# A change to a kernel

A Trainium2 kernel in Tile. Each change is traced through the code before it is run; then its result is given, and at the end why.

## The inputs

From the reference program:

~~~python
D_MODEL = 1024
BATCH = 1
SEQ = 256
DEPTH = 4
GRID_W = 64
CTX_LEN = 256
N_MIXERS = 3
ALPHA = (2 * DEPTH) ** 0.25
BETA = (8 * DEPTH) ** -0.25
LN_EPS = 1e-5
SCAN_BLOCK = 128
S5_GROUP = 16
S5_GROUPS = D_MODEL // S5_GROUP
S5_STATE = 64
ML_INNER = 2 * D_MODEL
ML_HEADS = 4
ML_HEAD_DIM = ML_INNER // ML_HEADS
ML_CONV = 3
CV_KERNEL = 31
FFN_HIDDEN = ((8 * D_MODEL // 3 + 255) // 256) * 256
FFN_CONV = 3
N_S5_LAYERS = (DEPTH + 2) // 3
N_ML_LAYERS = (DEPTH + 1) // 3
N_CV_LAYERS = DEPTH // 3
kernel_name = 'hybrid_s5_mlstm_conformer_prefix_trunk'
F32 = jnp.float32
~~~

The reference program's inputs, by name, type and shape:

~~~text
x: float32 [1, 256, 1024]
c: float32 [1, 1024]
ctx: float32 [1, 256, 1024]
c_ctx: float32 [1024]
mod_w: float32 [4, 1024, 6144]
mod_b: float32 [4, 6144]
post_ln_g: float32 [4, 2, 1024]
post_ln_b: float32 [4, 2, 1024]
ffn_w_gate: float32 [4, 1024, 2816]
ffn_w_up: float32 [4, 1024, 2816]
ffn_conv_w: float32 [4, 3, 3, 2816]
ffn_conv_b: float32 [4, 2816]
ffn_w_down: float32 [4, 2816, 1024]
s5_lambda_re: float32 [2, 2, 64, 64]
s5_lambda_im: float32 [2, 2, 64, 64]
s5_log_dt: float32 [2, 2, 64]
s5_b_re: float32 [2, 2, 64, 64, 16]
s5_b_im: float32 [2, 2, 64, 64, 16]
s5_c_re: float32 [2, 2, 64, 16, 64]
s5_c_im: float32 [2, 2, 64, 16, 64]
s5_d: float32 [2, 1024]
s5_w_glu: float32 [2, 1024, 2048]
s5_b_glu: float32 [2, 2048]
ml_w_up: float32 [1, 1024, 4096]
ml_conv_w: float32 [1, 3, 2048]
ml_conv_b: float32 [1, 2048]
ml_w_q: float32 [1, 2048, 2048]
ml_w_k: float32 [1, 2048, 2048]
ml_w_v: float32 [1, 2048, 2048]
ml_w_gates: float32 [1, 3, 2048, 16]
ml_b_gates: float32 [1, 16]
ml_gn_g: float32 [1, 2048]
ml_skip: float32 [1, 2048]
ml_w_down: float32 [1, 2048, 1024]
cv_w_in: float32 [1, 1024, 2048]
cv_b_in: float32 [1, 2048]
cv_dw_w: float32 [1, 31, 1024]
cv_dw_b: float32 [1, 1024]
cv_ln_g: float32 [1, 1024]
cv_ln_b: float32 [1, 1024]
cv_w_out: float32 [1, 1024, 1024]
cv_b_out: float32 [1, 1024]
~~~

## The kernel

This version passes the check below. Parts that the changes do not touch are left out, as marked.

~~~python
import math
from collections import deque
from contextlib import ExitStack
import numpy as np
import concourse.bass as bass
import concourse.tile as tile
from concourse import mybir
F32 = mybir.dt.float32
F32R = mybir.dt.float32r
AF = mybir.ActivationFunctionType
ALU = mybir.AluOpType
P = 128
D = 1024
DEPTH = 4
KD = D // P
FH = 2816
NF = FH // P
E = 2048
KE = E // P
NH = 4
HD = 512
G = 64
GS = 16
ALPHA = (2 * DEPTH) ** 0.25
EPS = 1e-5
NEG = -1e30
TWO_PI = 2.0 * math.pi
MAGIC = 12582912.0
# ... lines 29 to 31 left out
CTX, LAT = 0, 1
NB = 64 * 64
NH16 = 6
WHL = 5
W32 = 5
NF5 = 8
NKEEP = 3
PE_TAPS = (0, -2, 2, -4, 4, -6, 6)
POOL_TAPS = (-15, 15, -14, 14, -13, 13, -12, 12)
def rd(ap):
    return ap.bitcast(F32)
def view(ap, dims, off=0):
    return bass.AP(tensor=ap.tensor, offset=ap.offset + off, ap=[list(ap.ap[0])] + [list(d) for d in dims])
class Trunk:
    def __init__(self, ctx, tc, A, out):
        self.tc, self.nc, self.A, self.out = tc, tc.nc, A, out
        ep = lambda **k: ctx.enter_context(tc.tile_pool(**k))
        self.cp = ep(name="cp", bufs=1)
# ... lines 50 to 57 left out
        c = self.cp.tile([P, 560], F32, name="consts")
# ... lines 59 to 68 left out
        self.lncol = self.cp.tile([P, 2 * DEPTH, 2, KD], F32, name="lncol")
        nc.sync.dma_start(self.lncol, A["lncol"])
        self.mods = {}
        cc = self.cp.tile([P, KD, 2], F32, name="ccin")
        nc.sync.dma_start(cc, A["cc"])
        self.cs = self.cp.tile([P, KD, 32], F32, name="cs")
# ... lines 75 to 88 left out
    def fill(self, n=1):
        for _ in range(n):
            if self.fillers:
                self.fillers.popleft()()
    def drain(self):
        self.fill(len(self.fillers))
    def mm(self, name="mm"):
        return self.pm.tile([P, 512], F32, tag="mm", name=name)
    def acc(self, name="acc"):
        return self.pa.tile([P, 512], F32, tag="acc", name=name)
    def f5(self, name):
        return self.sp.tile([P, 512], F32, tag="f5", name=name, bufs=NF5)
    def slot(self, name, dt=F32):
        return self.hp.tile([P, 4096], dt, tag="h", name=name, bufs=NH16)
    def quarters(self, name, dt=F32R):
        st = {"n": 0}
        def get(_=None):
            i = st["n"] % 4
            if i == 0:
                st["t"] = self.slot(name, dt).rearrange("p (a n) -> p a n", a=4)
            st["n"] += 1
            q = st["t"][:, i]
            return q.rearrange("p (h n) -> p h n", h=2) if dt == F32R else q
        return get
    def zt(self, name):
        return self.zp.tile([P, D], F32, tag="z", name=name, bufs=4)
    def eng(self, n, rate_g=2.1, base_g=150.0, rate_v=1.04, base_v=70.0):
        v, g = self.load["V"] + n * rate_v + base_v, self.load["G"] + n * rate_g + base_g
        if v <= g:
            self.load["V"] = v
            return self.nc.vector
        self.load["G"] = g
        return self.nc.gpsimd
    def lo(self, out, src, hi, e=None):
        if e is None:
            e = self.lo_pat[self.lo_n % len(self.lo_pat)]
            self.lo_n += 1
        (self.nc.vector if e == "V" else self.nc.gpsimd).tensor_tensor(out=out, in0=src, in1=rd(hi), op=ALU.subtract)
    def split(self, src, hi, lo, e=None, he="A"):
        nc = self.nc
        if he == "A":
            nc.scalar.copy(hi, src)
        elif he == "V":
            nc.vector.tensor_copy(hi, src)
        else:
            nc.gpsimd.tensor_scalar(out=hi, in0=src, scalar1=1.0, scalar2=None, op0=ALU.mult)
        self.lo(lo, src, hi, e)
    def wraw(self, src, tag="w32", bufs=W32):
        w = self.wp.tile([P, 1024], F32, tag=tag, name=tag, bufs=bufs)
        dst = w if len(src.shape) == 2 else w.rearrange("p (k n) -> p k n", k=src.shape[1])
        self.last_w = self.nc.sync.dma_start(dst, src)
        return w
    def wload(self, src):
        w = self.wraw(src)
        hl = self.wp.tile([P, 2, 1024], F32R, tag="whl", name="whl", bufs=WHL)
        self.split(w, hl[:, 0], hl[:, 1])
        return hl
    def mm3(self, ps, wh, wl, xh, xl, first, last):
        mm = self.nc.tensor.matmul
        mm(ps, wh, xh, start=first, stop=False)
        mm(ps, wh, xl, start=False, stop=False)
        self.last_mm = mm(ps, wl, xh, start=False, stop=last)
    def dense(self, outs, X, spans):
        for a, b in spans:
            for ps, hls in outs:
                nk = len(X)
                kc = nk // len(hls)
                for k in range(nk):
                    w = hls[k // kc].rearrange("p h (k n) -> p h k n", k=kc)[:, :, k % kc]
                    x = X[k]
                    self.mm3(ps[:, a:b], w[:, 0], w[:, 1], x[:, 0, a:b], x[:, 1, a:b], k == 0, k == nk - 1)
# ... lines 160 to 178 left out
        def mms(t):
            ts = slice(t * P, (t + 1) * P)
            res = []
            for half in range(2):
                ps = self.acc(f"tl{t}")
                for k in range(nk):
                    w = hls[k][:, :, half * 512:(half + 1) * 512]
                    self.mm3(ps, X[k][:, 0, ts], X[k][:, 1, ts], w[:, 0], w[:, 1], k == 0, k == nk - 1)
                res.append(ps)
            return res
        return self.close(tts, mms, lambda t, r: [emit(t, half, r[half]) for half in range(2)], end)
    def close(self, tts, mms, emit, end, X=None):
        R, z, hdst, nxt = end
        if nxt and X is None:
            X = nxt["begin"]()
        pend, outs = None, []
# ... lines 195 to 216 left out
    def mod_units(self, l, order=(1, 0, 2, 4, 3, 5), ring=("w32", W32), late=False):
        nc, A = self.nc, self.A
        st = {}
        def begin():
            col = self.cp.tile([P, 6, KD, 2], F32, tag="mcol", name=f"mcol{l}", bufs=2)
            self.mods[l] = (col, self.dp.tile([4, D], F32, name=f"grow{l}"))
        def unit(v, k):
            if k == 0:
                mb = self.sp.tile([P, 256], F32, tag="mb", name="mb", bufs=1)
                nc.sync.dma_start(mb, A["modb"][l, v])
                st[v] = (mb, self.mm(f"mod{v}"))
            mb, ps = st[v]
            w = self.wraw(A["modw"][l, k * P:(k + 1) * P, v * D:(v + 1) * D], *ring)
            for q in range(4):
                nc.tensor.matmul(ps[32 * q:32 * q + 32, 0:256], self.cs[:, k, :], w[:, q * 256:(q + 1) * 256],
                                 start=(k == 0), stop=(k == KD - 1), skip_group_check=True)
        def finish(v):
            mb, ps = st.pop(v)
            col, grow = self.mods[l]
            r = self.sp.tile([P, 256], F32, tag="mrow", name=f"mrow{v}", bufs=1)
# ... lines 237 to 252 left out
    def ucols(self, l, sub, fold):
        nc = self.nc
        col, _ = self.mods[l]
# ... lines 256 to 258 left out
        ab = self.cp.tile([P, 2, KD, 2], F32, tag="ucol", name=f"ucol{l}{sub}", bufs=2)
# ... lines 260 to 265 left out
    def ut_pair(self, part, n, cols, X):
# ... lines 267 to 270 left out
        for k in range(KD):
# ... lines 272 to 274 left out
            u = self.sp.tile([P, 256], F32, tag="u2", name="u2", bufs=2)
# ... lines 276 to 284 left out
    def norm(self, dst, src, width, e="A"):
        nc = self.nc
        ns = (width + 511) // 512
        st = self.sp.tile([P, 2, 6], F32, tag="st", name="st", bufs=4)
        for i in range(ns):
            nc.vector.bn_stats(st[:, i, :], src[:, i * 512:(i + 1) * 512])
        mv = self.sp.tile([P, 4], F32, tag="mv", name="mv", bufs=4)
# ... lines 292 to 300 left out
    def rows(self, l, sub, tts):
        nc, A = self.nc, self.A
        blk = self.quarters("rows", F32)
        _, grow = self.mods[l]
        R = {}
# ... lines 306 to 317 left out
        hs = slice(half * 512, half * 512 + 512)
# ... lines 319 to 331 left out
    def post(self, R, z, t, dst):
        nc = self.nc
        if dst(t) is None:
            return
        e, q = (nc.vector, nc.sync) if self.final else (nc.gpsimd, nc.gpsimd)
        for half in range(2):
            hs = slice(half * 512, half * 512 + 512)
            hh = self.f5("hh")
            e.tensor_tensor(out=hh, in0=z[t][:, hs], in1=R["lng"][:, hs], op=ALU.mult)
            e.tensor_tensor(out=hh, in0=hh, in1=R["lnb"][:, hs], op=ALU.add)
            q.dma_start(dst(t)[:, hs], hh)
    def hdram(self, name):
        h = self.dp.tile([4, P, D], F32, name=name)
        return lambda t: h[t]
    def ffn(self, l, X, tts, hsrc, hdst, pool, nxt, mid=None):
# ... lines 347 to 351 left out
        cw = self.sp.tile([P, NF, 10], F32, tag="cw", name="cw", bufs=1)
# ... lines 353 to 371 left out
        def part(f0, f1, first, ts=tts, hook=None):
            def emit(t, half, ps):
                self.resid(R, z, hsrc, t, half, ps, first)
            self.natural([hid[f] for f in range(f0, f1)],
                         lambda half, k: A["fdn"][l, half, f0 + k:f0 + k + 2].rearrange("k p n -> p k n"), ts, emit, hook)
        def end(ts):
            part(12, 18, False, ts)
            return self.tail([hid[f] for f in range(18, 22)], lambda k: A["fdn"][l, :, 18 + k].rearrange("h p n -> p h n"), ts,
                             lambda t, half, ps: self.resid(R, z, hsrc, t, half, ps, False), (R, z, hdst, nxt))
        gu((0, 1), True)
        gu(range(2, 12))
        R = self.rows(l, 1, tts)
# ... lines 384 to 389 left out
        steps = deque(mid(z))
        def hook(n):
            for _ in range(min(n, len(steps))):
                steps.popleft()()
# ... lines 394 to 404 left out
        def tap(out, src, i):
            nc.vector.scalar_tensor_tensor(out=out, in0=src, scalar=w[:, i:i + 1], in1=out, op0=ALU.mult, op1=ALU.add)
# ... lines 407 to 423 left out
    def conformer(self, l, X, hsrc, hdst, pool, nxt):
        nc, A = self.nc, self.A
        V = nc.vector
        hact, dact, yact = self.quarters("hx"), self.quarters("dg"), self.quarters("cvy")
        cw = self.sp.tile([P, KD, 32], F32, tag="cw", name="cvw", bufs=1)
        nc.sync.dma_start(cw, A["cvdw"])
        cb = self.sp.tile([P, KD, 4], F32, tag="cb", name="cvb", bufs=1)
# ... lines 431 to 435 left out
        def span(o):
            return max(0, -o), 256 - max(0, o)
# ... lines 438 to 460 left out
            def prod(dst, o):
                a, b = span(o)
                nc.scalar.activation(s2(dst)[:, :, a:b], s2(hm)[:, :, a + o:b + o], AF.Copy, scale=cw[:, i, o + 15:o + 16])
# ... lines 464 to 499 left out
        Y = []
# ... lines 501 to 513 left out
    def finish(self, l, Y, src, tsrc, hsrc, hdst, nxt, bias=None):
        R = self.rows(l, 0, range(4))
        z = {t: self.zt(f"z{t}") for t in range(4)}
        self.natural(Y[:-4], src, range(4), lambda t, half, ps: self.resid(R, z, hsrc, t, half, ps, True, bias))
        X = self.tail(Y[-4:], tsrc, range(4), lambda t, half, ps: self.resid(R, z, hsrc, t, half, ps, False),
                      (R, z, hdst, nxt))
        return X, z
    def mlstm(self, l, X, hsrc, hdst, pool, nxt):
        nc, A = self.nc, self.A
        V = nc.vector
# ... lines 524 to 526 left out
        mc = self.sp.tile([P, KE, 6], F32, tag="cw", name="mlcol", bufs=1)
        nc.sync.dma_start(mc, A["mlcol"])
        bg = self.sp.tile([8, 2], F32, tag="bg", name="bg", bufs=1)
        nc.sync.dma_start(bg, A["mlbg"])
        dt = lambda n, *s: self.dp.tile([*s, P, 512], F32, name=n)
        xs, bs, vs, ss = dt("xs", KE), dt("bs", KE), dt("vs", NH, 4), dt("ss", NH, 4)
        us = self.dp.tile([KD, P, 2, 512], F32, name="us")
        for k in range(KD):
            nc.sync.dma_start(us[k], rd(X[k]))
        hc = self.sp.tile([P, KE, 2], F32, tag="hc", name="hc", bufs=1)
        V.tensor_scalar(out=hc, in0=mc[:, :, 4:6], scalar1=0.5, scalar2=None, op0=ALU.mult)
# ... lines 538 to 564 left out
        first = [True] * 4
        def gates(which, e, rhs_list, last):
            q = e % 4
            for j, r in enumerate(rhs_list):
                nc.tensor.matmul(gp[32 * q:32 * q + 16, :], wg[:, which, e, :], r, start=first[q],
                                 stop=last and j == len(rhs_list) - 1, skip_group_check=True)
                first[q] = False
# ... lines 572 to 647 left out
        def zunit(n=1):
            for _ in range(n):
                e = next(zn, None)
                if e is None:
                    return
                if not zst:
                    zst["t"] = self.slot("zz").rearrange("p (a n) -> p a n", a=8)
                pz = self.mm("pz")
                self.dense([(pz, [self.wload(A["mlup"][e, 1])])], X2, [(0, 512)])
                th = f5("th")
                nc.scalar.activation(th, pz, AF.Tanh, scale=0.5)
                V.scalar_tensor_tensor(out=zst["t"][:, e % 8], in0=th, scalar=1.0, in1=pz, op0=ALU.add, op1=ALU.mult)
        r8s = self.quarters("r8", F32)
        r8b = deque()
        def r8(name):
            if not r8b:
                q = r8s()
                r8b.extend([q[0:8, 0:512], q[0:8, 512:1024]])
            return r8b.popleft()
# ... lines 667 to 671 left out
        for fold, dst, j in ((self.foldi, gi, 0), (self.foldf, gf, 1)):
# ... lines 673 to 677 left out
        a8 = self.sp.tile([8, 512], F32, tag="a8", name="a8", bufs=1)
        V.tensor_scalar(out=t1, in0=gf, scalar1=-1.0, scalar2=None, op0=ALU.mult)
        V.tensor_tensor(out=t1, in0=t1, in1=gf, op=ALU.min)
        nc.scalar.activation(t2, t1, AF.Exp)
        nc.scalar.activation(t2, t2, AF.Ln, bias=1.0)
        V.tensor_scalar(out=t1, in0=gf, scalar1=0.0, scalar2=None, op0=ALU.min)
        V.tensor_tensor(out=lf, in0=t1, in1=t2, op=ALU.subtract)
        V.memset(t1, 1.0)
        def scan(out, d0, d1, init, op0, op1, bwd):
            if not bwd:
                V.tensor_tensor_scan(out=out, data0=d0, data1=d1, initial=init, op0=op0, op1=op1)
                return
            for a, b in ((0, 256), (256, 512)):
                ini = init if a == 0 else out[:, 0:1]
                rv = lambda x: view(x, [[-1, 256]], off=b - 1)
                V.tensor_tensor_scan(out=rv(out), data0=rv(d0), data1=rv(d1), initial=ini, op0=op0, op1=op1)
        Fb, gb = r8("Fb"), r8("gb")
        def both(dst, tmpb, d0, d1, init, op0, op1):
            scan(dst, d0, d1, init, op0, op1, False)
            scan(tmpb, d0, d1, init, op0, op1, True)
            V.tensor_scalar(out=dst, in0=dst, scalar1=self.dmask[:, 0:1], scalar2=None, op0=ALU.mult)
            V.scalar_tensor_tensor(out=dst, in0=tmpb, scalar=self.dmask[:, 1:2], in1=dst, op0=ALU.mult, op1=ALU.add)
        both(Fc, Fb, t1, lf, 0.0, ALU.mult, ALU.add)
        V.tensor_tensor(out=a8, in0=gi, in1=Fc, op=ALU.subtract)
        both(g8, gb, t1, a8, 0.0, ALU.mult, ALU.max)
        V.tensor_tensor(out=m8, in0=Fc, in1=g8, op=ALU.add)
        nc.scalar.activation(m8, m8, AF.Exp, scale=-1.0)
        V.tensor_scalar(out=g8, in0=g8, scalar1=-1.0, scalar2=None, op0=ALU.mult)
        gm = self.cp.tile([P, 4, 2, 8], F32, name="gm")
# ... lines 707 to 712 left out
        Y = []
        yact = self.quarters("Y")
        def stage_a(hd):
# ... lines 716 to 726 left out
            VV = []
            for s in range(4):
                v = f5("vr")
                nc.sync.dma_start(v, vs[hd, s])
                if s % 2 == 0:
                    v2 = self.wp.tile([P, 2, 1024], F32R, tag="whl", name="V", bufs=WHL)
# ... lines 733 to 736 left out
        def stage_w(hd, t, ab):
# ... lines 738 to 740 left out
            den = self.sp.tile([P, 8], F32, tag="den", name="den", bufs=3)
# ... lines 742 to 771 left out
            return pw
        def stage_t(t, pw, pt):
            for s in range(2 if t < 2 else 4):
                nc.tensor.transpose(pt[s][:, t * P:(t + 1) * P], pw[:, s * P:(s + 1) * P], self.ident)
        def stage_p(pt):
            PT = []
            pact = self.quarters("PT")
            for s in range(4):
                a = 0 if s < 2 else 256
                x = pact()
                self.split(pt[s][:, a:], x[:, 0, a:], x[:, 1, a:], e="V")
                PT.append(x)
            return PT
        def stage_v(t, PT, VV):
            nb = 2 if t < 2 else 4
            ts = slice(t * P, (t + 1) * P)
            ps = self.mm("pv")
            for s in range(nb):
                self.mm3(ps, PT[s][:, 0, ts], PT[s][:, 1, ts], VV[s][:, 0], VV[s][:, 1], s == 0, s == nb - 1)
            n = f5("hn")
            self.norm(n, ps, 512)
            return n
# ... lines 794 to 808 left out
        for hd in range(NH + 1):
# ... lines 810 to 822 left out
            if hd < NH:
                PT = stage_p(pt)
# ... lines 825 to 829 left out
    def s5_small(self, o, blk):
        nc, A = self.nc, self.A
        V = nc.vector
        S = [self.f5(f"s5s{i}").rearrange("p (a n) -> p a n", a=4) for i in range(3)]
        lre, dt, ang, mag = (S[0][:, i] for i in range(4))
        t1, t2, nr, rr = (S[1][:, i] for i in range(4))
        sn, cs_, lim, _ = (S[2][:, i] for i in range(4))
        crci = self.sp.tile([P, 2, 128], F32, tag="crci", name=f"crci{o}", bufs=1)
        cr, ci = crci[:, 0], crci[:, 1]
        for h in range(2):
            hs = slice(64 * h, 64 * h + 64)
            nc.sync.dma_start(lre[hs], A["s5lam"][o, 0])
            nc.sync.dma_start(lim[hs], A["s5lam"][o, 1])
        nc.sync.dma_start(dt, A["s5dt"][o:o + 1].broadcast_to([P, 128]))
        tt = lambda out, a, b, op: V.tensor_tensor(out=out, in0=a, in1=b, op=op)
        ts1 = lambda out, a, s, op: V.tensor_scalar(out=out, in0=a, scalar1=s, scalar2=None, op0=op)
        ts1(lre, lre, -1e-4, ALU.min)
        nc.scalar.activation(dt, dt, AF.Exp)
        tt(t1, lre, dt, ALU.mult)
        nc.scalar.activation(mag, t1, AF.Exp)
        tt(ang, lim, dt, ALU.mult)
        V.tensor_scalar(out=rr, in0=ang, scalar1=1.0 / TWO_PI, scalar2=MAGIC, op0=ALU.mult, op1=ALU.add)
        ts1(rr, rr, MAGIC, ALU.subtract)
        for cst in (C1, C2, C3):
            V.scalar_tensor_tensor(out=ang, in0=rr, scalar=-cst, in1=ang, op0=ALU.mult, op1=ALU.add)
        V.tensor_scalar(out=ang, in0=ang, scalar1=math.pi, scalar2=-math.pi, op0=ALU.min, op1=ALU.max)
        nc.scalar.activation(sn, ang, AF.Sin)
        nc.scalar.activation(cs_, ang, AF.Sin, scale=0.5)
        tt(cs_, cs_, cs_, ALU.mult)
        V.tensor_scalar(out=cs_, in0=cs_, scalar1=-2.0, scalar2=1.0, op0=ALU.mult, op1=ALU.add)
        PW = [blk(f"pw{d}").rearrange("p (k r g) -> p k r g", k=8, r=2) for d in range(2)]
        for d in range(2):
            ds = slice(64 * d, 64 * d + 64)
            tt(PW[d][:, 0, 0], mag[:, ds], cs_[:, ds], ALU.mult)
            tt(PW[d][:, 0, 1], mag[:, ds], sn[:, ds], ALU.mult)
            lbr, lbi = PW[d][:, 0, 0], PW[d][:, 0, 1]
            ts1(nr[:, ds], lbr, -1.0, ALU.add)
            tt(t1[:, ds], nr[:, ds], lre[:, ds], ALU.mult)
            tt(t2[:, ds], lbi, lim[:, ds], ALU.mult)
            tt(cr[:, ds], t1[:, ds], t2[:, ds], ALU.add)
            tt(t1[:, ds], lbi, lre[:, ds], ALU.mult)
            tt(t2[:, ds], nr[:, ds], lim[:, ds], ALU.mult)
            tt(ci[:, ds], t1[:, ds], t2[:, ds], ALU.subtract)
        tt(t1, lre, lre, ALU.mult)
        tt(t2, lim, lim, ALU.mult)
        tt(t1, t1, t2, ALU.add)
        V.reciprocal(mag, t1)
        tt(cr, cr, mag, ALU.mult)
        tt(ci, ci, mag, ALU.mult)
        w = self.f5("pww").rearrange("p (a n) -> p a n", a=2)
        for d in range(2):
            for base, n in ((1, 1), (2, 2), (4, 4)):
                x = PW[d][:, 0:n]
                br = PW[d][:, base - 1, 0].unsqueeze(1).to_broadcast([P, n, 64])
                bi = PW[d][:, base - 1, 1].unsqueeze(1).to_broadcast([P, n, 64])
                dst = PW[d][:, base:base + n]
                w1 = w[:, 0, 0:n * 64].rearrange("p (a n) -> p a n", a=n)
                w2 = w[:, 1, 0:n * 64].rearrange("p (a n) -> p a n", a=n)
                tt(w1, x[:, :, 0], br, ALU.mult)
                tt(w2, x[:, :, 1], bi, ALU.mult)
                tt(dst[:, :, 0], w1, w2, ALU.subtract)
                tt(w1, x[:, :, 0], bi, ALU.mult)
                tt(w2, x[:, :, 1], br, ALU.mult)
                tt(dst[:, :, 1], w1, w2, ALU.add)
        a8 = self.cp.tile([P, 2, 2, 2, 32], F32, tag="s5a8", name=f"s5a8_{o}", bufs=1)
        for g2 in range(2):
            hs = slice(64 * g2, 64 * g2 + 64)
            for d in range(2):
                p8 = PW[d][hs, 7]
                for ri in range(2):
                    V.tensor_copy(a8[hs, 0, d, ri, :], p8[:, 0, g2::2])
                ts1(a8[hs, 1, d, 0, :], p8[:, 1, g2::2], -1.0, ALU.mult)
                V.tensor_copy(a8[hs, 1, d, 1, :], p8[:, 1, g2::2])
        return dict(PW=PW, cr=cr, ci=ci, a8=a8, o=o)
    def s5_load(self, o, b, qb, qc):
        src = self.A["s5q"][o, b]
        if qc is None:
            self.nc.gpsimd.dma_start(qb, src)
            return qb[:, 0:512], qb[:, 512:1024]
        self.nc.sync.dma_start(qb, src[:, 0:512])
        self.nc.sync.dma_start(qc, src[:, 512:1024])
        return qb, qc
    def s5_sign(self, qb, qc, cz, e):
        nc = self.nc
        w4 = lambda x: x.rearrange("p (w d g s) -> p w d g s", w=2, d=2, g=8)
        qb, qc = w4(qb), w4(qc)
        cz = cz.rearrange("p (d g n) -> p d g n", d=2, g=8)
        dst = [view(cz[:, d], [[64, 4], [48, 2], [1, 16]]) for d in range(2)]
        src = [qc[:, 0, d].rearrange("p (i j) s -> p i j s", j=2) for d in range(2)]
        if e is nc.gpsimd:
            for x in (qb[:, 1], qc[:, 0]):
                e.tensor_scalar(out=x, in0=x, scalar1=self.sgn, scalar2=None, op0=ALU.mult)
# ... lines 922 to 927 left out
        for d in range(2):
            nc.scalar.copy(dst[d], src[d])
    def s5_params(self, S, b, qb, qc, cz):
        nc = self.nc
        V = nc.vector
# ... lines 933 to 935 left out
        X = w4(self.f5("s5x"))
        tmp = w4(self.f5("s5xt"))
        bc = lambda x: view(x, [[64, 2], [1, 8], [0, GS]], off=8 * b)
        crb, cib = bc(S["cr"]), bc(S["ci"])
        for w, a, c, op in ((0, 0, 1, ALU.subtract), (1, 1, 0, ALU.add)):
            V.tensor_tensor(out=X[:, w], in0=qb[:, a], in1=crb, op=ALU.mult)
            V.tensor_tensor(out=tmp[:, w], in0=qb[:, c], in1=cib, op=ALU.mult)
            V.tensor_tensor(out=X[:, w], in0=X[:, w], in1=tmp[:, w], op=op)
        return qc, X, cz
    def cmul(self, e, out, pw, ri_off, k0, st, b, X1, X2, n, j0, tmp):
        dims = lambda ri: view(pw, [[1, 8], [st * 128, n], [0, GS]], off=k0 * 128 + ri * 64 + 8 * b)
        xv = lambda x: x.unsqueeze(2).to_broadcast([P, 8, n, GS])
        ov = out.rearrange("p g (j s) -> p g j s", j=8)[:, :, j0:j0 + n]
        tv = tmp.rearrange("p (g j s) -> p g j s", g=8, j=8)[:, :, j0:j0 + n]
        e.tensor_tensor(out=ov, in0=dims(0), in1=xv(X1), op=ALU.mult)
        e.tensor_tensor(out=tv, in0=dims(1), in1=xv(X2), op=ALU.mult)
        e.tensor_tensor(out=ov, in0=ov, in1=tv, op=ALU.subtract)
    def s5_binc(self, S, d, b, X, out, tmp, e):
        out = out.rearrange("p (g n) -> p g n", g=8)
        k0, st, j0, jc = (6, -1, 0, 7) if d == 0 else (0, 1, 1, 0)
        self.cmul(e, out, S["PW"][d], 0, k0, st, b, X[:, 0, d], X[:, 1, d], 7, j0, tmp)
        ov = out.rearrange("p g (j s) -> p g j s", j=8)[:, :, jc]
        if e is self.nc.gpsimd:
            self.nc.scalar.copy(ov, X[:, 0, d])
        else:
            e.tensor_copy(ov, X[:, 0, d])
        return out
    def s5_g(self, S, d, b, qc, out, tmp, e, dgt):
        out = out.rearrange("p (g n) -> p g n", g=8)
        k0, st = (0, 1) if d == 0 else (7, -1)
        self.cmul(e, out, S["PW"][d], 0, k0, st, b, qc[:, 0, d], qc[:, 1, d], 8, 0, tmp)
        (self.nc.gpsimd if e is self.nc.gpsimd else self.nc.sync).dma_start(dgt[b, :, d].rearrange("p (g n) -> p g n", g=8), out)
    def s5_bt(self, Bp, bt):
        nc = self.nc
        for h in range(2):
            tp = self.pre("btp")
            for i in range(4):
                nc.tensor.transpose(tp[:, i * P:(i + 1) * P], Bp[:, h * 4 + i, :], self.ident)
            nc.scalar.copy(bt[:, h * 512:h * 512 + 512], tp)
    def s5_k(self, b, cz, Bp, dcol):
        nc = self.nc
        V = nc.vector
# ... lines 978 to 986 left out
        V.scalar_tensor_tensor(out=kc[:, 112:128], in0=self.diag16, scalar=dcol[:, b:b + 1], in1=kc[:, 112:128],
                               op0=ALU.mult, op1=ALU.add)
        V.tensor_tensor(out=kc[:, 112:128], in0=kc[:, 112:128], in1=kp[:, 128:144], op=ALU.add)
        nc.scalar.copy(kc[:, 128:240], kp[:, 144:256])
        return kc
    def s5_m(self, kc, Mt):
        nc = self.nc
        Mt = Mt.rearrange("p (g n) -> p g n", g=8)
        for j4 in range(2):
            tp = self.mm("mtp")
            for jj in range(4):
                w0 = (7 - (j4 * 4 + jj)) * 16
                nc.tensor.transpose(tp[:, jj * P:(jj + 1) * P], kc[:, w0:w0 + 128], self.ident)
            nc.scalar.copy(view(Mt, [[16, 4], [128, 8], [1, 16]], off=j4 * 64),
                           tp.rearrange("p (j g s) -> p j g s", j=4, g=8))
        return Mt
    def s5_scol(self, cols):
        nc = self.nc
        res = []
        for v, cv in enumerate(cols):
            sc = self.cp.tile([P, 8, KD, 2], F32, tag=f"scol{v}", name=f"scol{v}", bufs=1)
# ... lines 1008 to 1015 left out
    def s5_u(self, part, v, U, scol):
        nc = self.nc
        r = 1 if part == CTX else 0
        for q in range(4):
            ps = self.acc("up")
            rows = slice(32 * q, 32 * q + 32)
            for g in range(16):
                nc.tensor.transpose(ps[:, g * 32:(g + 1) * 32], v[rows, g], self.ident[rows, rows])
            u = U[:, q * 16:(q + 1) * 16].rearrange("p (k g) c -> p k g c", k=2)
            p4 = ps.rearrange("p (k g c) -> p k g c", k=2, g=8)
            sv = lambda x: view(x, [[2, 2], [2 * KD, 8], [0, 32]], off=q * 4 + r)
            nc.vector.tensor_tensor(out=u, in0=p4, in1=sv(scol[0]), op=ALU.mult)
            (nc.gpsimd if q % 2 else nc.vector).tensor_tensor(out=u, in0=u, in1=sv(scol[1]), op=ALU.add)
    def s5_inc(self, part, b, U, bt, ST):
        nc = self.nc
        ps = self.mm("inc")
        for gi in range(8):
            a, e, g2 = gi // 4, (gi % 4) // 2, gi % 2
            for d in range(2):
                q = 2 * d + e
                ov = view(ps[32 * q:32 * q + 32], [[128, 2], [1, 64]], off=a * 256 + g2 * 64)
                nc.tensor.matmul(ov, U[:, 8 * b + gi, :], bt[:, d, gi * P:gi * P + P], start=True, stop=True, skip_group_check=True)
        i1 = self.f5("i1")
        nc.scalar.copy(i1, ps)
        return lambda: self.s5_inct(part, b, i1, ST)
    def s5_inct(self, part, b, i1, ST):
        nc = self.nc
        p2 = self.mm("inct")
        for a in range(2):
            for ri in range(2):
                nc.tensor.transpose(view(p2, [[128, 2], [1, 64]], off=ri * 256 + a * 64),
                                    i1[:, a * 256 + ri * 128:a * 256 + ri * 128 + 128], self.ident)
        moves = [(0, 0, ST[part], 1, 31, 64), (1, 1, ST[part], 31, 31, -64)]
        if part == CTX:
            moves += [(0, 31, ST[LAT], 0, 1, 64), (1, 0, ST[LAT], 0, 1, 64)]
        for d, c0, dst, slot, n, step in moves:
            off = d * 2048 + slot * 64 if dst.shape[1] == 4096 else d * 64
            nc.scalar.copy(view(dst, [[32, 2], [1, 4], [step, n]], off=off + 4 * b),
                           view(p2, [[256, 2], [32, 4], [1, n]], off=d * 128 + c0))
    def s5_mu(self, part, b, U, Mt, Y0):
        nc = self.nc
        ps = self.acc("mu")
        for a in range(2):
            for q in range(4):
                nc.tensor.matmul(ps[32 * q:32 * q + 32, a * P:(a + 1) * P], U[:, 8 * b + 4 * a + q, :], Mt[:, 4 * a + q, :],
                                 start=True, stop=True, skip_group_check=True)
        nc.scalar.copy(Y0[:, 2 * b:2 * b + 2].rearrange("p a n -> p (a n)"), ps[:, 0:256])
    def s5_scan(self, ST, a8, steps):
        for k in steps:
            self.s5_step(self.nc.vector, ST[k // 32], k % 32, ST[(k + 1) // 32], (k + 1) % 32, a8)
    def s5_step(self, e, src, i, dst, j, a, n=1, st=128, c0=0, w=32):
        y1, y2 = (self.sp.tile([P, n * 4 * w], F32, tag=t, name=t, bufs=2) if n == 1 else self.f5(t)[:, 0:n * 4 * w]
                  for t in ("sy1", "sy2"))
        ds = lambda x: 2048 if x.shape[1] == 4096 else 64
        for d in ((0, 1) if n > 1 else (None,)):
            if d is None:
                dims = lambda x, ri=32: [[ds(x), 2], [ri, 2], [1, w]]
                adims, ydims, o, oa, oy = [[64, 2], [32, 2], [1, w]], [[2 * w, 2], [w, 2], [1, w]], lambda x: 0, 0, 0
            else:
                dims = lambda x, ri=32: [[st, n], [ri, 2], [1, w]]
                adims, ydims, o = [[0, n], [32, 2], [1, w]], [[2 * w, n], [w, 2], [1, w]], lambda x: d * ds(x)
                oa, oy = d * 64, d * 2 * n * w
            A8 = [view(a[:, v].rearrange("p d r g -> p (d r g)"), adims, off=oa + c0) for v in range(2)]
            v1, v2 = view(y1, ydims, off=oy), view(y2, ydims, off=oy)
            cur = view(dst, dims(dst), off=o(dst) + j * 64 + c0)
            e.tensor_tensor(out=v1, in0=view(src, dims(src), off=o(src) + i * 64 + c0), in1=A8[0], op=ALU.mult)
            e.tensor_tensor(out=v2, in0=view(src, dims(src, -32), off=o(src) + i * 64 + 32 + c0), in1=A8[1], op=ALU.mult)
            e.tensor_tensor(out=v1, in0=v1, in1=cur, op=ALU.add)
            e.tensor_tensor(out=cur, in0=v1, in1=v2, op=ALU.add)
    def s5_st(self):
        ST = [self.slot(f"ST{i}") for i in range(2)]
        self.nc.vector.memset(ST[0][:, 0:64], 0.0)
        self.nc.vector.memset(ST[0][:, 2048:2112], 0.0)
        return ST
    def s5_sa(self, ST, part):
        nc = self.nc
        SA = self.slot("SA").rearrange("p (d n) -> p d n", d=2)
        for d in range(2):
            for hf in ((0, 1) if d == 0 else (1, 0)):
                for ri in range(2):
                    for g2 in range(2):
                        o, step = (hf * 1024, 64) if d == 0 else (4032 - hf * 1024, -64)
                        src = view(ST[part][64 * g2:64 * g2 + 64], [[step, 16], [1, 32]], off=o + ri * 32)
                        dst = view(SA[64 * ri:64 * ri + 64, d], [[64, 16], [1, 32]], off=hf * 1024 + g2 * 32)
                        nc.scalar.copy(dst, src)
        return SA
    def s5_y(self, part, SA, Y0, dgt, Yx, colmajor, keep={}):
        nc = self.nc
        for ab in range(2):
            yg = self.zt("yg").rearrange("p (j a s) -> p j a s", j=8, a=8)
            for h in range(2):
                b0 = (ab * 2 + h) * 2
                gt = []
                for b in (b0, b0 + 1):
                    g = keep.get(b)
                    if g is None:
                        g = self.wp.tile([P, 2, 1024], F32, tag="whl", name="gt", bufs=WHL)
# ... lines 1113 to 1117 left out
                for a in range(4):
                    b, gi = b0 + a // 2, (a % 2) * 4
                    for d in range(2):
                        for q in range(4):
                            g = 8 * b + gi + q
                            lhs = view(SA[:, d], [[64, 32]], off=(g % 2) * 32 + g // 2)
                            nc.tensor.matmul(ps[32 * q:32 * q + 32, a * P:(a + 1) * P], lhs,
                                             gt[a // 2][:, d, (gi + q) * P:(gi + q + 1) * P],
# ... lines 1126 to 1128 left out
            for e in range(2):
                tp = self.mm("yt")
                for r in range(4):
                    nc.tensor.transpose(tp[:, r * P:(r + 1) * P], yg[:, e * 4 + r].rearrange("p a s -> p (a s)"), self.ident)
                src = view(tp, [[32, 4], [128, 4], [1, 32]])
                if colmajor:
                    dims, off = [[1024, 4], [64, 4], [2, 32]], part * 256 + e
                else:
                    dims, off = [[1024, 4], [1, 4], [8, 32]], part * 256 + e * 4
                self.split(src, view(Yx[ab], dims, off), view(Yx[ab], dims, off + 512), e="V")
    def glu(self, l, o, Yx):
        nc, A = self.nc, self.A
        V = nc.vector
        X = [Yx[k // 4][:, k % 4] for k in range(KD)]
        row = self.quarters("rows", F32)
        g, bias = row("g"), row("bias")
        R = dict(gl=g, gc=g, lng=row("lng"), lnb=row("lnb"))
        _, grow = self.mods[l]
# ... lines 1147 to 1166 left out
            def mms(acc, t, k, w):
                ts = slice(t * P, (t + 1) * P)
                self.mm3(acc, X[k][:, 0, ts], X[k][:, 1, ts], w[:, 0], w[:, 1], k == 0, k == KD - 1)
# ... lines 1170 to 1176 left out
                def chunk(k):
                    if k % 2 == 0:
                        hls[k] = self.wload(A["glu"][o, half, int(gate), k:k + 2].rearrange("k p n -> p k n"))
                    return hls[k - k % 2][:, :, (k % 2) * 512:(k % 2) * 512 + 512]
                def rest(t, ks, ws):
                    for k, w in zip(ks, ws):
                        mms(accs[t], t, k, w)
# ... lines 1184 to 1197 left out
    def s5_dcol(self, o):
        dcol = self.sp.tile([P, KD], F32, tag="dcol", name="dcol", bufs=1)
        self.nc.sync.dma_start(dcol, self.A["s5d"][o])
        return dcol
    def s5_first(self, hsrc, hdst, nxt):
        nc, A, tc = self.nc, self.A, self.tc
        self.pre = self.acc
        V = nc.vector
        zt = self.zt
        dgt = self.dp.tile([8, P, 2, 1024], F32, name="dgt0")
        ST = self.s5_st()
        pA, pB = self.slot("pA"), self.slot("pB")
        cell = lambda p, i: p[:, i * D:i * D + D]
        pw = deque([cell(pA, 0), cell(pA, 1)])
        tv, tg, Gp = cell(pA, 2), cell(pA, 3), cell(pB, 0)
        S = self.s5_small(0, lambda n: pw.popleft())
# ... lines 1214 to 1217 left out
        R, Q = {}, {}
        def load(b):
            Q[b] = self.s5_load(0, b, self.f5("qb"), qcs[b % 2])
        def prep_v(b):
            self.s5_sign(*Q[b], czs[b % 2], V)
            qc, X, cz = self.s5_params(S, b, *Q[b], czs[b % 2])
            R[b] = cz, [self.s5_binc(S, d, b, X, zt("Bp"), tv, V) for d in range(2)]
        def prep_t(b):
            cz, Bp = R[b]
            bt = self.wp.tile([P, 2, 1024], F32, tag="whl", name="bt", bufs=WHL)
            for d in range(2):
                self.s5_bt(Bp[d], bt[:, d])
            R[b] = bt, self.s5_k(b, cz, Bp, dcol)
        keep = {}
        def gload(b):
            nc.gpsimd.dma_start(qcs[2 + b % 2], A["s5q"][0, b, :, 512:1024])
        def gmat(b):
            q = qcs[2 + b % 2]
            nc.gpsimd.tensor_scalar(out=q[:, 0:256], in0=q[:, 0:256], scalar1=self.sgn, scalar2=None, op0=ALU.mult)
            if b + 1 < 8:
                gload(b + 1)
            q = q.rearrange("p (w d g s) -> p w d g s", w=2, d=2, g=8)
            gk = None
            if b >= 8 - NKEEP:
                gk = keep[b] = self.wp.tile([P, 2, 1024], F32, tag="whl", name="gt", bufs=WHL)
            for d in range(2):
                self.s5_g(S, d, b, q, Gp if gk is None else gk[:, d], tg, nc.gpsimd, dgt)
        vs = []
        def vload(part):
            v = self.wp.tile([P, 2048], F32, tag="whl", name="v", bufs=WHL).rearrange("p (g n) -> p g n", g=16)
            nc.sync.dma_start(v, A["v0"][part])
            vs.append(v)
# ... lines 1250 to 1266 left out
        U = [U2[:, 0], U2[:, 1]]
        Y0 = self.slot("Y0").rearrange("p (h a n) -> p h a n", h=2, a=16)
        for part in (CTX, LAT):
# ... lines 1270 to 1272 left out
        for b in range(8):
            bt, kc = R.pop(b)
            tr = [self.s5_inc(part, b, U[part], bt, ST) for part in (CTX, LAT)]
            Mt = self.s5_m(kc, self.wp.tile([P, 1024], F32, tag="w32", name="Mt", bufs=W32))
# ... lines 1277 to 1290 left out
        R = part = None
        for p_ in (CTX, LAT):
# ... lines 1293 to 1295 left out
            SA = self.s5_sa(ST, p_)
# ... lines 1297 to 1312 left out
        X = nxt["begin"]()
        for ps in range(4):
            end = run(ps)
            self.fill(self.nf3)
            if ps == 1:
                nxt["pair"](CTX, zs, X)
            if ps == 2:
                for t in (0, 1):
                    self.post(R, zs, t, hdst)
        return self.close((2, 3), *end, (R, zs, hdst, nxt), X), zs
    def s5_prep_units(self, out):
        o = 1
        dp = lambda n, s: self.dp.tile(s, F32, name=n)
# ... lines 1326 to 1328 left out
        def small():
            pA, pB = self.slot("pA"), self.slot("pB")
            st["c"] = [cell(p, i) for p in (pA, pB) for i in range(4)]
            pw = deque(st["c"][0:2])
            st["S"] = self.s5_small(o, lambda n: pw.popleft())
            st["dcol"] = self.s5_dcol(o)
            out.update(S=st["S"], dbt=dbt, dgt=dgt, dkc=dkc)
        V, GP = self.nc.vector, self.nc.gpsimd
        def load(b):
            qb, qc = self.s5_load(o, b, self.zt("qbc"), None)
            cz = self.f5("s5cz")
            self.s5_sign(qb, qc, cz, GP)
            st[b] = qb, qc, cz
        def params(b):
            st["p"] = self.s5_params(st["S"], b, *st.pop(b))
        def binc(b, d):
            st[f"B{d}"] = self.s5_binc(st["S"], d, b, st["p"][1], st["c"][4 + d], st["c"][2], V)
        def bt(b, d):
            self.s5_bt(st[f"B{d}"], st["c"][6])
            self.nc.scalar.dma_start(dbt[b, :, d], st["c"][6])
        def m(b):
            kc = self.s5_k(b, st["p"][2], [st["B0"], st["B1"]], st["dcol"])
            self.nc.scalar.dma_start(dkc[:, b], kc[:, 0:240])
        def g(b, d):
            self.s5_g(st["S"], d, b, st["p"][0], st["c"][3], self.zt("s5t"), GP, dgt)
        def both(*fs):
            def run():
                for f in fs:
                    f()
            return run
# ... lines 1359 to 1364 left out
        return u
    def s5_part(self, prep, part, z):
        nc, A = self.nc, self.A
        V = nc.vector
        if part == CTX:
            prep["ns"] = self.dp.tile([512, D], F32, name="ns")
            prep["U"] = self.slot("U").rearrange("p (a g c) -> p a g c", a=2, g=G)
            cy = self.sp.tile([P, 128], F32, tag="cy", name="cy", bufs=1)
            ST = prep["ST"] = [self.slot("ST0"), cy]
            V.memset(ST[0][:, 0:64], 0.0)
            V.memset(ST[0][:, 2048:2112], 0.0)
        else:
            ST = prep["ST"]
            cy, ST[LAT] = ST[LAT], self.slot("ST1")
        ns, U = prep["ns"], prep["U"][:, part]
        ring = lambda n: self.wp.tile([P, 2048], F32, tag="whl", name=n, bufs=WHL)
        bts = deque()
        def btload():
            bt = self.wp.tile([P, 2, 1024], F32, tag="whl", name="bt", bufs=WHL)
            self.last_bt = nc.sync.dma_start(bt, prep["dbt"][len(bts)])
            bts.append(bt)
        def start():
            for _ in range(self.npre[part]):
                btload()
            for t in (2 * part, 2 * part + 1):
                nc.sync.dma_start(ns[t * P:(t + 1) * P], z[t])
            if part == CTX:
                w = prep["U"][:, LAT].rearrange("p g c -> p (g c)").rearrange("p (j d) -> p j d", j=8)
                src = bass.AP(tensor=ns.tensor, offset=ns.offset, ap=[[256, 4], [8 * D, 32], [D, 8], [1, 256]])
                nc.sync.dma_start(w, src)
            else:
                w = self.slot("w")[:, 0:2048].rearrange("p (j d) -> p j d", j=8)
                for e in range(2):
                    for q in range(4):
                        src = bass.AP(tensor=ns.tensor, offset=ns.offset + (256 + e) * D + 256 * q,
                                      ap=[[2 * D, 32], [64 * D, 4], [1, 256]])
                        nc.sync.dma_start(w[32 * q:32 * q + 32, 4 * e:4 * e + 4], src)
            prep["w"] = w
        def unit():
            v = ring("v").rearrange("p (g n) -> p g n", g=16)
            nc.scalar.copy(v.rearrange("p g (j s) -> p j g s", j=8), prep["w"].rearrange("p j (g s) -> p j g s", s=GS))
            with self.tc.issue_after(self.last_mm.ins):
                self.s5_u(part, v, U, prep["scol"])
        pend = deque()
        def inc(b):
            if b == len(bts):
                btload()
            pend.append(self.s5_inc(part, b, U, bts[b], ST))
            if b:
                pend.popleft()()
        def scan():
            with self.tc.issue_after(self.last_norm.ins):
                if part == LAT:
                    V.tensor_copy(ST[LAT][:, 0:64], cy[:, 0:64])
                    V.tensor_copy(ST[LAT][:, 2048:2112], cy[:, 64:128])
                self.s5_scan(ST, prep["S"]["a8"], range(0, 31) if part == CTX else range(31, 63))
        steps = [start, unit] + [lambda b=b: inc(b) for b in range(8)] + [lambda: pend.popleft()()]
        if part == CTX:
            prep["scan"] = scan
            return steps
        return steps + [scan]
    def s5_last(self, prep, z, hsrc, hdst, nxt, rest=()):
        nc = self.nc
        zt = self.zt
        c8 = lambda x: x.rearrange("p (g n) -> p g n", g=8)
        lat = self.s5_part(prep, LAT, z)
        lat[0]()
        prep["scan"]()
        lat[1]()
        for f in lat[2:]:
            f()
        ST, U2 = prep["ST"], prep["U"]
        for u in rest:
            u()
        Yk = self.slot("Y0")
        Y0 = Yk[:, 0:2048].rearrange("p (a n) -> p a n", a=16)
        kcs = Yk[:, 2048:3968].rearrange("p (b n) -> p b n", b=8)
        with self.tc.issue_after(self.last_bt.ins):
            nc.sync.dma_start(kcs, prep["dkc"])
        for b in range(8):
            self.s5_mu(LAT, b, U2[:, LAT], self.s5_m(kcs[:, b], zt("mt")), Y0)
        SA = self.s5_sa(ST, LAT)
        Yx = [self.slot(f"Yx{i}", F32R).rearrange("p (q h n) -> p q h n", q=4, h=2) for i in range(2)]
        self.s5_y(LAT, SA, Y0, prep["dgt"], Yx, True)
        R, part = self.glu(3, 1, Yx)
        zs = {t: self.zt(f"z{t}") for t in (2, 3)}
# ... lines 1451 to 1454 left out
    def next_x(self, cols):
        def begin():
            x = self.quarters("X")
            return [x() for k in range(KD)]
        return dict(begin=begin, pair=lambda part, z, X: self.ut_pair(part, z, cols(), X))
    def input_h(self):
        A = self.A
        return lambda t: A["ctx"][t * P:(t + 1) * P] if t < 2 else A["x"][(t - 2) * P:(t - 1) * P]
    def run(self):
# ... lines 1464 to 1466 left out
        hs = [self.input_h()] + [self.hdram(f"h{i}") for i in range(7)] + [out]
        prep = {}
        pool = dict(fill=2, cf=2, m3=29, vf=(2, 0, 0, 0, 0, 0, 0, 0) + (2, 2, 2, 2) * 6, z0=4, a1=4, at=2, zt=((0, 1, 0, 1), (0, 1, 0, 1), (1, 1, 1, 1), (1, 1, 1, 1), (0, 0, 0, 0)))
        pool["vfill"] = lambda: self.s5_prep_units(prep)
        pool["afill"] = lambda: self.mod_units(2)
        nx = lambda l, sub, fold: self.next_x(lambda: self.ucols(l, sub, fold))
# ... lines 1473 to 1476 left out
        m3 = self.mod_units(3, (1, 0, 2, 4, 3, 5))
        m3.insert(19, lambda: prep.update(scol=self.s5_scol(self.ucols(3, 0, 5))))
        self.fillers.extend(m3[:pool["m3"]])
        X, z = self.conformer(2, X, hs[4], hs[5], pool, nx(2, 1, 4))
        h6 = lambda t: hs[6](t) if t >= 2 else None
        _, z = self.ffn(2, X, range(4), hs[5], h6, pool, None, lambda z: self.s5_part(prep, CTX, z))
        X, z = self.s5_last(prep, z, hs[6], hs[7], nx(3, 1, 6), m3[pool["m3"]:])
        self.lo_pat = "VG"
        self.final = True
        self.ffn(3, X, lat, hs[7], hs[8], pool, None)
def layout(I):
    f = lambda n: np.asarray(I[n])
    c = np.ascontiguousarray
    R = {}
# ... lines 1491 to 1510 left out
    cr, ci = (f(n).reshape(2, 2, 8, 8, GS, 64).transpose(0, 2, 5, 1, 3, 4) for n in ("s5_c_re", "s5_c_im"))
# ... lines 1512 to 1552 left out
def kernel(**inputs):
    import concourse.bacc as bacc
    from concourse.bass_utils import run_bass_kernel_spmd
    arrays = {f"in_{n}": np.ascontiguousarray(a) for n, a in layout(inputs).items()}
    nc = bacc.Bacc("TRN2", target_bir_lowering=False, num_devices=1)
    A = {n[3:]: nc.dram_tensor(n, a.shape, mybir.dt.from_np(a.dtype), kind="ExternalInput").ap() for n, a in arrays.items()}
    out = nc.dram_tensor("out", (256, D), F32, kind="ExternalOutput").ap()
    with tile.TileContext(nc, schedule_with_timeline_sim=True) as tc:
        with ExitStack() as ctx:
            Trunk(ctx, tc, A, out).run()
    r = run_bass_kernel_spmd(nc, [arrays], core_ids=[0])
    return np.asarray(r.results[0]["out"]).reshape(1, 256, D)
~~~

## The check

Each version is built for the chip and then run in the instruction-level simulator with its race detector on. The run must end, and the outputs must be finite and agree with the reference within bounds. A version can fail by a data race, a semaphore race, a deadlock, NaN or inf, wrong values, a read of memory that it has not written, or a refusal by the build. The simulator fills memory that was never written with NaN and refuses most reads of bytes that still belong to an earlier tile. Tile gives a tile its slot at its first write; tiles of one tag take their slots in the order in which the code first writes them, while other ready work may be reordered; a deadlock over slots is found when the kernel is built.

## Change 1, to the kernel above

~~~diff
--- before.py
+++ after.py
@@ -891,16 +891,22 @@
                 tt(w1, x[:, :, 0], bi, ALU.mult)
                 tt(w2, x[:, :, 1], br, ALU.mult)
                 tt(dst[:, :, 1], w1, w2, ALU.add)
-        a8 = self.cp.tile([P, 2, 2, 2, 32], F32, tag="s5a8", name=f"s5a8_{o}", bufs=1)
-        for g2 in range(2):
-            hs = slice(64 * g2, 64 * g2 + 64)
-            for d in range(2):
-                p8 = PW[d][hs, 7]
-                for ri in range(2):
-                    V.tensor_copy(a8[hs, 0, d, ri, :], p8[:, 0, g2::2])
-                ts1(a8[hs, 1, d, 0, :], p8[:, 1, g2::2], -1.0, ALU.mult)
-                V.tensor_copy(a8[hs, 1, d, 1, :], p8[:, 1, g2::2])
-        return dict(PW=PW, cr=cr, ci=ci, a8=a8, o=o)
+        a8, a16 = (self.cp.tile([P, 2, 2, 2, 32], F32, tag=t, name=f"{t}_{o}", bufs=1) for t in ("s5a8", "s5a16"))
+        for d in range(2):
+            p8 = PW[d][:, 7]
+            p16 = w[:, d, 0:128].rearrange("p (r g) -> p r g", r=2)
+            tt(w[:, d, 128:192], p8[:, 1], p8[:, 1], ALU.mult)
+            tt(p16[:, 0], p8[:, 0], p8[:, 0], ALU.mult)
+            tt(p16[:, 0], p16[:, 0], w[:, d, 128:192], ALU.subtract)
+            V.scalar_tensor_tensor(out=p16[:, 1], in0=p8[:, 0], scalar=2.0, in1=p8[:, 1], op0=ALU.mult, op1=ALU.mult)
+            for dst, pw in ((a8, p8), (a16, p16))[:1 + o]:
+                for g2 in range(2):
+                    hs = slice(64 * g2, 64 * g2 + 64)
+                    for ri in range(2):
+                        V.tensor_copy(dst[hs, 0, d, ri, :], pw[hs, 0, g2::2])
+                    ts1(dst[hs, 1, d, 0, :], pw[hs, 1, g2::2], -1.0, ALU.mult)
+                    V.tensor_copy(dst[hs, 1, d, 1, :], pw[hs, 1, g2::2])
+        return dict(PW=PW, cr=cr, ci=ci, a8=a8, a16=a16, o=o)
     def s5_load(self, o, b, qb, qc):
         src = self.A["s5q"][o, b]
         if qc is None:
@@ -1045,13 +1051,13 @@
             for ri in range(2):
                 nc.tensor.transpose(view(p2, [[128, 2], [1, 64]], off=ri * 256 + a * 64),
                                     i1[:, a * 256 + ri * 128:a * 256 + ri * 128 + 128], self.ident)
-        moves = [(0, 0, ST[part], 1, 31, 64), (1, 1, ST[part], 31, 31, -64)]
+        moves = [(0, 0, ST[part], 1, 31, 1), (1, 31, ST[part], 1, 31, -1)]
         if part == CTX:
-            moves += [(0, 31, ST[LAT], 0, 1, 64), (1, 0, ST[LAT], 0, 1, 64)]
+            moves += [(0, 31, ST[LAT], 0, 1, 1), (1, 0, ST[LAT], 0, 1, 1)]
         for d, c0, dst, slot, n, step in moves:
             off = d * 2048 + slot * 64 if dst.shape[1] == 4096 else d * 64
-            nc.scalar.copy(view(dst, [[32, 2], [1, 4], [step, n]], off=off + 4 * b),
-                           view(p2, [[256, 2], [32, 4], [1, n]], off=d * 128 + c0))
+            nc.scalar.copy(view(dst, [[32, 2], [1, 4], [64, n]], off=off + 4 * b),
+                           view(p2, [[256, 2], [32, 4], [step, n]], off=d * 128 + c0))
     def s5_mu(self, part, b, U, Mt, Y0):
         nc = self.nc
         ps = self.acc("mu")
@@ -1082,6 +1088,21 @@
             e.tensor_tensor(out=v2, in0=view(src, dims(src, -32), off=o(src) + i * 64 + 32 + c0), in1=A8[1], op=ALU.mult)
             e.tensor_tensor(out=v1, in0=v1, in1=cur, op=ALU.add)
             e.tensor_tensor(out=cur, in0=v1, in1=v2, op=ALU.add)
+    def s5_pairs(self, ST, part, a8, c0, w):
+        V = self.nc.vector
+        self.s5_step(V, ST[part], 1, ST[part], 2, a8, 15, 128, c0, w)
+        if part == CTX:
+            self.s5_step(V, ST[CTX], 31, ST[LAT], 0, a8, 1, 128, c0, w)
+    def s5_scan2(self, ST, part, S):
+        V = self.nc.vector
+        T = ST[part]
+        for m in range(16 if part == CTX else 15):
+            dst, j = (T, 2 * m + 2) if m < 15 else (ST[LAT], 0)
+            self.s5_step(V, T, 2 * m, dst, j, S["a16"])
+            if part == LAT and m in (3, 7, 11):
+                self.s5_step(self.nc.gpsimd, T, 2 * m - 6, T, 2 * m - 5, S["a8"], 4)
+        if part == LAT:
+            self.s5_step(V, T, 24, T, 25, S["a8"], 4)
     def s5_st(self):
         ST = [self.slot(f"ST{i}") for i in range(2)]
         self.nc.vector.memset(ST[0][:, 0:64], 0.0)
@@ -1412,13 +1433,18 @@
             pend.append(self.s5_inc(part, b, U, bts[b], ST))
             if b:
                 pend.popleft()()
+            if b in (2, 4, 6):
+                self.s5_pairs(ST, part, prep["S"]["a8"], 4 * b - 8, 8)
+        def last():
+            pend.popleft()()
+            self.s5_pairs(ST, part, prep["S"]["a8"], 24, 8)
         def scan():
             with self.tc.issue_after(self.last_norm.ins):
                 if part == LAT:
                     V.tensor_copy(ST[LAT][:, 0:64], cy[:, 0:64])
                     V.tensor_copy(ST[LAT][:, 2048:2112], cy[:, 64:128])
-                self.s5_scan(ST, prep["S"]["a8"], range(0, 31) if part == CTX else range(31, 63))
-        steps = [start, unit] + [lambda b=b: inc(b) for b in range(8)] + [lambda: pend.popleft()()]
+                self.s5_scan2(ST, part, prep["S"])
+        steps = [start, unit] + [lambda b=b: inc(b) for b in range(8)] + [last]
         if part == CTX:
             prep["scan"] = scan
             return steps
~~~

### Trace

Step 1. The hunks in order.
- `s5_small`: adds cp tile tag `s5a16` beside `s5a8` (256 fp32 per partition, 1 KiB). It computes `p16` in `w` and fills `a8`, and `a16` when o is 1.
- `s5_inct`: direction 1 moves are written with ascending slots and descending source columns.
- New `s5_pairs` (vector, `f5` scratch `sy1`/`sy2` when n > 1) and `s5_scan2` (vector and gpsimd, reads `a16`/`a8`).
- `s5_part`: pairs are called at inc 2, 4 and 6 and in `last`; `scan` calls `s5_scan2`.

Step 2. `s5_small`. `w` is `f5` viewed [P, 2, 256]. `w[:, d, 0:128]` viewed r=2 holds p16, and `w[:, d, 128:192]` holds the square of the imaginary part, so they are disjoint. p16 real is re² − im². Imaginary is (re·2)·im. Both are right for λ^16. `PW[d][:, 7]` is [P, 2, 64], and its last writer is the base 4, n 4 trip, cells 4 to 7. Each copy writes 32 columns from `g2::2`, input and output both on the same 64 partitions. `[:1 + o]` leaves `a16` unwritten for o = 0. Is it read then? `s5_scan2` is reached only from `s5_part`, with `prep["S"]`, which is built with o = 1. The copies into `a8` have the same contents as before. This hunk closes.

Step 3. `s5_inct`, direction 1. The old form sent column 1+j to slot 31−j. The new form sends column 31−j to slot 1+j. For j=0: old column 1 to slot 31, new column 31 to slot 1; the old form with j=30 also gives column 31 to slot 1. For j=30 the new form gives column 1 to slot 31. The mapping is identical. `off` for a 4096-wide tile is 2048 + 64 and the last slot is 2048+1984, inside it. Offset d·128 + 31 with step −1 stays inside p2. The one-column moves into `cy` are unaltered, since n = 1.

Step 4. `s5_pairs` shapes. n=15 and w=8 need 15·4·8 = 480 columns of a 512 `f5` tile. Offset `oy = d*2*15*8` is 240 for d=1. Source slots are 1, 3, ..., 29 and destination slots 2, 4, ..., 30, with st = 128. So even slot 2m+2 becomes inc[2m+2] + λ8·inc[2m+1]. For the CTX tail, n=1 and w=8 use the `d is None` path: adims [[64,2],[32,2],[1,8]] at offset c0, source slot 31 and destination slot 0 of `ST[LAT]`. The scratch holds 32 columns and ydims spans 2·16. `ds(dst)` is 64 for `cy` (128 wide), so it addresses 0..63 for d=0 and 64..127 for d=1. Legal.

Step 5. Are the columns there when pairs read them? At b=2, `inc(2)` pops the transposer of b=1, so b=0 and 1 (columns 0..7) are moved and c0 is 0. b=4: c0 = 8, transposers 2 and 3 done. b=6: c0 = 16, transposers 4 and 5. `last` pops b=7 and takes c0 = 24. All four groups are covered. For CTX, `cy` slot 0 has been written by the `moves` for those columns before they are read. At that time `ST[LAT]` is `cy`, since `prep["ST"] = [self.slot("ST0"), cy]`.

Step 6. `s5_scan2` for LAT. m=0: slot 0 to 2 with a16; m=14: 28 to 30. At m=3, `2m-6` = 0, n=4: sources 0, 2, 4, 6 and destinations 1, 3, 5, 7, with the even ones final (slot 6 was written at m=2). m=7 covers 8..14 to 9..15, m=11 covers 16..22 to 17..23, and the tail covers 24..30 to 25..31. n=4, w=32 gives 512 scratch columns, an exact fit. gpsimd operands are all SBUF. The recurrence closes if slot 0 is right.

Step 7. `s5_scan2` for CTX. m=0..14 go 0 to 2, up to 28 to 30. m=15 takes `dst, j = (ST[LAT], 0)`: slot 30 of ST0 into slot 0 of `ST[LAT]`. Which tile is `ST[LAT]` when this runs? The closure `scan` of the CTX call holds list `ST`, the same object as `prep["ST"]`. The LAT call does `ST = prep["ST"]` and then `cy, ST[LAT] = ST[LAT], self.slot("ST1")`, which changes that very list. `s5_last` runs, in this order:
`lat = self.s5_part(prep, LAT, z)`; `lat[0]()`; `prep["scan"]()`; `lat[1]()`.
So the CTX scan runs after the replacement, and `ST[LAT]` is the new ST1, not `cy`. The old CTX scan used `range(0, 31)`, ending at slot 31 of CTX, and never touched `ST[LAT]`; step k=31 belonged to the LAT scan, after the copies from `cy`.

Step 8. Who has written ST1 slot 0 before m=15? `s5_step` does `e.tensor_tensor(out=v1, in0=v1, in1=cur, op=ALU.add)` with `cur = view(dst, ..., off=0)`, columns 0..63 and 2048..2111. `lat[0]` is `start`: it stores z to `ns` and loads `w` from `ns` into its own slot, with no write to ST1. The LAT `s5_inct` moves come later and only write slots 1..31. The only writer of slot 0 is `V.tensor_copy(ST[LAT][:, 0:64], cy[:, 0:64])` with its partner, in the LAT scan, last of `lat`. The third instruction of m=15 thus reads bytes of a tile that has had no write, before its first write (the fourth instruction). The read precedes the only initialising write in the code's order, whatever the schedule.

Step 9. Does a later line make up for it? The LAT scan copies `cy` over ST1 slot 0, discarding the m=15 result. `cy` holds inc0 + λ8·inc31, without λ16·x30. So even with zeros in that memory the LAT carry would lack the CTX history and the values would be wrong. That is a second fault, met later.

Step 10. Remaining places. `s5_first` is partly left out; `s5_scan` still stands for it, and S still carries `a8`. The f5 ring has 8 buffers and a step holds only two scratch tiles, used at once. `issue_after(self.last_norm.ins)` adds an edge only on the norm instruction's own engine, so the gpsimd steps rely on Tile's tracked dependencies on ST1.

Step 11. Weighing. Certain and first met is the read of ST1 slot 0 before any write to it, in the CTX scan at m=15. The lost carry follows from the same mistaken list entry, but is met later. NaN could be how the unwritten memory shows itself, yet the cause is the unwritten read. The forecast is a failure as a read of memory never written.

Verdict before the run: it reads memory that it has not written, or goes out of bounds (chance of passing: 3 in 100).

### Result

The version read memory that it had not written, or went out of bounds.

~~~text
RuntimeError: Attempt to read data for sbuf tensor ST1_22399 (id: 2395) accessed memory that's potentially conflicting with
  - hid_21174 (line 102, 
~~~

## Trying a fix

Steps 7 to 9 found it. ST1_22399 is the LAT tile swapped into the shared list; the read at m=15 met bytes still held by hid_21174, whose line 102 is the allocation in `slot`. The message is cut there. CTX needs its own `cy`, which also restores the carry.

~~~diff
--- before.py
+++ after.py
@@ -1444,5 +1444,5 @@
                     V.tensor_copy(ST[LAT][:, 0:64], cy[:, 0:64])
                     V.tensor_copy(ST[LAT][:, 2048:2112], cy[:, 64:128])
-                self.s5_scan2(ST, part, prep["S"])
+                self.s5_scan2([ST[CTX], cy] if part == CTX else ST, part, prep["S"])
         steps = [start, unit] + [lambda b=b: inc(b) for b in range(8)] + [last]
         if part == CTX:
~~~

At m=15 the CTX scan now adds λ16 times slot 30 to `cy`, which already holds inc0 + λ8·inc31, so the LAT copies carry the full history. Columns 0 to 127 of `cy` fit the step's views, and ST1 is first written by the LAT moves, as before the change. No tile is added. The remaining risk is a fault hidden later, in the paired LAT steps on gpsimd; the arithmetic there closes, so a pass is likely. Chance of passing: 88 in 100.

The patched version passed the check.

The run confirms, in the simulator and not on a chip, that the patch cures the fault: CTX trip m=15 now reads and updates written `cy`, and the LAT scan copies the result. It adds no ordering of its own and gives up no part of the change. The other uses of `ST[LAT]` in the CTX steps, in `s5_inct` and `s5_pairs`, are right while those steps run before the swap; their call sites are partly left out. No hunk was tested alone.

## Why change 1 failed

A vector instruction's read, that of a read-modify-write included, needs an earlier writer of the same bytes in the tile that its name holds when the call is made. The rule comes from the code, where `s5_step` reads `cur` in its add before it writes it, and from the check's refusal of bytes that belong to an earlier tile.



A chip would be harmed too, by the code: the m=15 result in ST1 would be overwritten from a `cy` that lacks λ16·x30 of the context (not run).

The trace in hindsight. Steps 7 and 8 decided it, and both hold. The lost carry of step 9 is real in the failing version; the patched version does not have it, since m=15 there lands in `cy`. Steps 4 and 6 hold on a recount: 15·4·8 = 480 and 4·4·32 = 512 columns, both within `f5`, and slots 1 to 29 feed 2 to 30. Step 8's claim that nothing else wrote ST1 slot 0 rested on printed lines. For the simulator, the pass settles the gpsimd odd steps and the tracked dependencies that step 10 left to Tile. `s5_first` is partly left out, and the use of `s5_scan` that step 10 assumes there is not printed.

To carry over. When a change makes a deferred closure use a list entry it did not use before, check which object that entry holds at the time of the call, and whether each read there, that of a read-modify-write included, has an earlier writer.
